# Transformer layer step with differential attention, retention and gated convolutional feed-forward

A Trainium2 kernel in Tile, and a series of changes to it. Each change is traced through the code, then its result is given.

The kernel handles 1,032 token columns (1,024 prompt tokens and 8 samples) in three segments of 344, and splits fp32 operands into high and low parts that `prod3` combines in three matmuls per contraction block. Until `closed(fixed)`, PE runs in code order: the main loop over `blocks_left` computes projections into `zT` tiles, and `tick` resumes the generators `side` (attention heads, then retention heads) and `pager` (sample attention) between matmuls. Heads wait on `seen` for their projections and, all but the last retention head, spill results to the DRAM buffers `md`, which `stage_m` loads back. After that, generators such as `norms_stage` and `finish` are interleaved with the output, feed-forward and final products, with PE no longer held to code order. Rotating slots per tag, and semaphores that the framework derives from tile accesses, order the rest, apart from the `issue_after` edges in `page`.

## The inputs

The reference program's inputs, by name, type and shape:

~~~text
x_prompt: float32 [1, 1024, 1024]
x_sample: float32 [8, 1, 1024]
state_ret: float32 [1, 8, 4, 128, 128]
cache_k: float32 [1, 80, 128, 4, 2, 64]
cache_v: float32 [1, 80, 128, 4, 128]
state_conv: float32 [1, 8, 2, 2816]
page_table: int32 [8, 8]
norm_mix_pre: float32 [1, 1024]
norm_mix_post: float32 [1, 1024]
w_in: float32 [1, 1024, 3584]
w_o: float32 [1, 1024, 1024]
lambda_q1: float32 [1, 64]
lambda_k1: float32 [1, 64]
lambda_q2: float32 [1, 64]
lambda_k2: float32 [1, 64]
subln_g: float32 [1, 128]
norm_ffn_pre: float32 [1, 1024]
norm_ffn_post: float32 [1, 1024]
w_ffn_in: float32 [1, 1024, 5632]
conv_w: float32 [1, 3, 2816]
conv_b: float32 [1, 2816]
w_ffn_out: float32 [1, 2816, 1024]
~~~

## The kernel

This version passes the check below. Parts that the changes do not touch are left out, as marked.

~~~python
import math
from contextlib import ExitStack
import concourse.bass as bass
import concourse.tile as tile
from concourse import mybir
from concourse.bass import ds
from concourse._compat import with_exitstack
F32 = mybir.dt.float32
F32R = mybir.dt.float32r
I32 = mybir.dt.int32
AF = mybir.ActivationFunctionType
ALU = mybir.AluOpType
AX = mybir.AxisListType
PS = bass.MemoryType.PSUM
DR = bass.MemoryType.DRAM
P = 128
D = 1024
T = 1024
NS = 8
TT = T + NS
SEG = TT // 3
YN = 256
YS = (TT - YN) // 2
ND = D // P
DFF = 2816
NF = DFF // P
H = 4
NPAGE = 8
NPOOL = 80
EPS = 1e-6
LAM0 = 0.8 - 0.6 * math.exp(0.0)
RSC = 128.0 ** -0.5
C_ID, C_ONE, C_KD, C_EV, C_OD, C_M8, C_SEL, C_M2, C_NH = 0, 128, 256, 260, 261, 262, 270, 302, 430
C_W = 438
def col_blocks(n):
    return [(c, min(P, n - c)) for c in range(0, n, P)]
D_RATE, E_RATE, R_RATE, K_PACE, V_PACE = 1.55, 0.85, 0.5, 1.1, 0.85
PG_BUFS, AHEAD, TAIL = 4, 2, 2
V_AHEAD, V_POOL = 3, (1,)
WARM = 11
@with_exitstack
def step_kernel(ctx: ExitStack, tc: tile.TileContext, gam, g128, xT, w_in, w_o, w_f, w_y, norms, ngb, cst, subln,
                lams, rdec, alibi, alibi_s, kpool, vpool, ptab, sret, cw, cb, sconv,
                yT, yN, rsp, rss, kT, vT, cvp, cvs):
    nc = tc.nc
    def opened(name, side="left"):
        cm = tc.tile_pool(name=name, bufs=1, side=side, reuse_waits="tile")
        return cm, cm.__enter__()
    def closed(*cms):
        for cm in cms:
            cm.__exit__(None, None, None)
    c_cm, cp = opened("consts")
    w_cm, wp = opened("weights")
    sp_cm, sp = opened("segs", "right")
    dp = ctx.enter_context(tc.tile_pool(name="spill", bufs=1, space=DR))
    qa = ctx.enter_context(tc.tile_pool(name="banks", bufs=1, space=PS))
    NB = {"mm": 2, "S": 3, "t": 2, "o": 1}
    def bank(tag, name):
        return qa.tile([P, 512], F32, tag=tag, bufs=NB[tag], name=name)
    def bank4(tag, name):
        return bank(tag, name).rearrange("p (a b) -> p a b", b=P)
    gn = cp.tile([P, 4, ND], F32, name="gn")
    nc.scalar.dma_start(gn, norms)
    ct = cp.tile([P, C_W], F32, name="ct")
    nc.scalar.dma_start(ct, cst)
    ident = ct[:, C_ID:C_ID + P]
    ones = ct[:, C_ONE:C_ONE + P]
    nh = ct[:, C_NH:C_NH + 8]
    ones_r = cp.tile([P, P], F32R, name="ones_r")
    nc.vector.tensor_copy(ones_r, ones)
    x1d = dp.tile([P, ND, TT], F32, name="x1d")
    md = [dp.tile([P, TT], F32, name=f"md{i}") for i in range(8)]
    warm = cp.tile([P, 1], F32, name="warm")
    nc.gpsimd.memset(warm, 0.0)
    nc.scalar.activation(warm, warm, AF.Exp)
    raw_dmas = []
    def load_w(src):
        raw = wp.tile([P, ND, P], F32, tag="wraw", bufs=2, name="wraw")
        raw_dmas.append(nc.sync.dma_start(raw, src).ins)
        return raw
    def split_w(raw, pl=None, tag="", parts=1, bufs=2):
        pl = pl or wp
        hi = pl.tile([P, ND, P], F32R, tag="wh" + tag, bufs=bufs, name="wh")
        lo = pl.tile([P, ND, P], F32R, tag="wl" + tag, bufs=bufs, name="wl")
        for i in range(parts):
            k = slice(i * ND // parts, (i + 1) * ND // parts)
            nc.scalar.activation(hi[:, k], raw[:, k], AF.Copy)
            nc.vector.tensor_tensor(lo[:, k], raw[:, k], hi[:, k].bitcast(F32), ALU.subtract)
        return hi, lo
    def prod3(ps, wh, wl, ah, al, order, n0, n1, first=True, last=True):
        for i, k in enumerate(order):
            nc.tensor.matmul(ps, lhsT=wh[:, k, :], rhs=ah[:, k, n0:n1], start=(first and i == 0), stop=False)
            nc.tensor.matmul(ps, lhsT=wh[:, k, :], rhs=al[:, k, n0:n1], start=False, stop=False)
            nc.tensor.matmul(ps, lhsT=wl[:, k, :], rhs=ah[:, k, n0:n1], start=False,
                             stop=(last and i == len(order) - 1))
    def rstd_1(pl, acc):
        n = acc.shape[1]
        blks = col_blocks(n)
        nb = len(blks)
        n1 = bank("t", "n1")[:, 0:nb]
        nc.vector.memset(n1[:, nb - 1:nb], 0.0)
        for b, (c, w) in enumerate(blks):
            nc.tensor.matmul(n1[0:w, b:b + 1], lhsT=acc[:, c:c + w], rhs=ones[:, 0:1], start=True, stop=True)
        ms = pl.tile([P, nb], F32, tag="ms", bufs=2, name="ms")
        nc.vector.tensor_scalar(ms, n1, 1.0 / D, EPS, ALU.mult, ALU.add)
        rr = pl.tile([P, nb], F32, tag="rr", bufs=2, name="rr")
        nc.gpsimd.tensor_tensor(rr, ms, nh[:, 0:nb], ALU.pow)
        rs = pl.tile([P, 2, nb], F32R, tag="rs", bufs=2, name="rs")
        nc.vector.tensor_copy(rs[:, 0, :], rr)
        nc.vector.tensor_tensor(rs[:, 1, :], rr, rs[:, 0, :].bitcast(F32), ALU.subtract)
        dg = pl.tile([P, 2, n], F32R, tag="dg", bufs=1, name="dg")
        for b, (c, w) in enumerate(blks):
            for i in range(2):
                nc.vector.tensor_scalar(dg[:, i, c:c + w], ident[:, 0:w], rs[:, i, b:b + 1].bitcast(F32), None,
                                        ALU.mult)
        return dg
    def rstd_2(dg):
        n = dg.shape[2]
        bc = bank("t", "bc")[:, 0:n]
        for i in range(2):
            nc.tensor.matmul(bc, lhsT=ones_r, rhs=dg[:, i, :], start=(i == 0), stop=(i == 1))
        return bc
    def new_acc(pl, bufs=1, n=SEG):
        return pl.tile([P, n], F32, tag="acc", bufs=bufs, name="acc")
    def add_sq(pl, acc, src, first, eng, dve=False, bufs=3):
        if first:
            nc.scalar.activation(acc, src, AF.Square)
        else:
            sq = pl.tile([P, acc.shape[1]], F32, tag="sq", bufs=bufs, name="sq")
            if dve:
                nc.vector.tensor_tensor(sq, src, src, ALU.mult)
            else:
                nc.scalar.activation(sq, src, AF.Square)
            eng.tensor_tensor(acc, acc, sq, ALU.add)
    fixed = tc.manual_schedule(engines={mybir.EngineType.PE})
    fixed.__enter__()
    pa_cm, pa = opened("pa")
    px_cm, px = opened("px")
    wz = px.tile([P, 512], mybir.dt.bfloat16, name="wz")
    nc.vector.memset(wz, 0.0)
    wps = bank("t", "wps")
    for _ in range(WARM):
        nc.tensor.matmul(wps, lhsT=wz[:, 0:P], rhs=wz, start=True, stop=True)
    def aux(shape=None, name="aux", dt=F32):
        return pb.tile(shape or [P, TT], dt, tag="aux", bufs=8, name=name)
    rbc = pa.tile([P, TT], F32, name="rbc")
    raws = [wp.tile([P, ND, P], F32, tag="wraw", bufs=2, name="wraw") for _ in range(2)]
    raws.append(px.tile([P, ND, P], F32, name="wraw"))
    xraw = [px.tile([P, ND, SEG], F32, name=f"xraw{s}") for s in range(3)]
# ... lines 150 to 159 left out
    zs = pa.tile([P, 28, NS], F32, name="zs")
    nc.gpsimd.memset(zs, 0.0)
    xhl, accs = [], []
    def prep_x(s):
        a = sp.tile([P, ND, SEG + 2], F32R, tag="seg", bufs=6, name="xh")
        b = sp.tile([P, ND, SEG + 2], F32R, tag="seg", bufs=6, name="xl")
        for k in range(ND):
            nc.scalar.activation(a[:, k, 0:SEG], xraw[s][:, k, :], AF.Identity, scale=gn[:, 0, k:k + 1])
            nc.vector.scalar_tensor_tensor(b[:, k, 0:SEG], xraw[s][:, k, :], gn[:, 0, k:k + 1],
                                           a[:, k, 0:SEG].bitcast(F32), ALU.mult, ALU.subtract)
        xhl.append((a, b))
    def squares_x(s):
        acc = new_acc(px)
        for k in range(ND):
            add_sq(px, acc, xraw[s][:, k, :], k == 0, nc.gpsimd, dve=(k % 4 == 3))
        return acc
    def x_rstd(s, dg):
        bc = rstd_2(dg)
        nc.vector.tensor_copy(rbc[:, s * SEG:(s + 1) * SEG], bc)
    Z = {}
    seen = set()
    def z_unit(e, s, w, ps):
        prod3(ps, *w, *xhl[s], range(ND), 0, SEG)
    def z_evac(e, s, ps):
        scale = 0.125 if 16 <= e < 20 else (RSC if 4 <= e < 8 else 1.0)
        if e not in Z:
            Z[e] = pa.tile([P, TT], F32, tag="zT", bufs=8, name="z")
        seen.add((e, s))
        z = Z[e]
        sl = slice(s * SEG, (s + 1) * SEG)
# ... lines 190 to 192 left out
        if s == 2:
            nc.gpsimd.tensor_copy(zs[:, e, :], z[:, T:TT])
            if 20 <= e < 24:
                nc.scalar.dma_start(kT[e - 20], z)
# ... lines 197 to 201 left out
    for s in range(3):
        prep_x(s)
        if s == 0:
            w3.append(split_w(raws[2], px, "x", bufs=1))
        units = [(e, s, bank(next(tags), "ps_in")[:, 0:SEG]) for e in head]
        if s == 0:
            for k in range(ND):
                for i in range(2):
                    prod3(units[i][2], *w3[i], *xhl[0], [k], 0, SEG, first=(k == 0), last=(k == ND - 1))
            z_unit(head[2], 0, w3[2], units[2][2])
            acc = squares_x(0)
        else:
            for i, (e, _, ps) in enumerate(units):
                z_unit(e, s, w3[i], ps)
                if i == 0:
                    dg = rstd_1(px, acc)
                if i == 1:
                    x_rstd(s - 1, dg)
                    for p in pend:
                        z_evac(*p)
                    pend = []
            acc = squares_x(s)
        pend += units
    w_next = split_w(load_w(w_in[17]))
    raw_next = load_w(w_in[21])
    def x_last(dg):
        x_rstd(2, dg)
        for p in pend:
            z_evac(*p)
    LATE = {}
    def tail_a():
# ... lines 233 to 237 left out
        msd = pb.tile([P, 4, NS], F32, name="msd")
# ... lines 239 to 241 left out
        ld = pa.tile([P, 2], F32, name="ld")
# ... lines 243 to 245 left out
        le = pa.tile([P, 2], F32, name="le")
        nc.scalar.activation(le, ld, AF.Exp)
        nlam = pa.tile([P, 1], F32, name="nlam")
        nc.vector.scalar_tensor_tensor(nlam, le[:, 1:2], LAM0, le[:, 0:1], ALU.subtract, ALU.subtract)
        lcol = pa.tile([P, 1], F32, name="lcol")
        nc.vector.scalar_tensor_tensor(lcol, ct[:, C_OD:C_OD + 1], nlam, ct[:, C_EV:C_EV + 1],
                                       ALU.mult, ALU.add)
        gs = pa.tile([P, 1], F32, name="gs")
        nc.scalar.dma_start(gs, subln)
    pb = pd = pk = msd = nlam = lcol = gs = None
    def m_out(name):
        return pb.tile([P, TT], F32, tag="mt", bufs=1, name=name)
    def transpose4(src, evac):
        tp = bank4("t", "tp")
        for i, a in enumerate(src):
            nc.tensor.transpose(tp[:, i, :], a, ident)
        evac(tp[:, 0:len(src), :])
    def blocks(z, g):
        return [z[:, (4 * g + i) * P:(4 * g + i + 1) * P] for i in range(4)]
    def sub_norm(on, n, c=1.0):
        ss = pa.tile([P, n], F32, tag="ss", bufs=2, name="ss")
        for i in range(n):
            sq = pb.tile([P, P], F32, tag="sqn", bufs=2, name="sqn")
            nc.scalar.activation(sq, on[:, i, :], AF.Square, accum_out=ss[:, i:i + 1])
        nc.vector.tensor_scalar(ss, ss, 1.0 / (c * c * P), EPS / (c * c), ALU.mult, ALU.add)
        rr = pa.tile([P, n], F32, tag="rrn", bufs=2, name="rrn")
        nc.gpsimd.tensor_tensor(rr, ss, nh[:, 0:n], ALU.pow)
        nc.vector.tensor_tensor(on, on, rr.unsqueeze(2).broadcast_to([P, n, P]), ALU.mult)
    ready = {}
    def diff_prep(h):
# ... lines 276 to 279 left out
        ks = [pd.tile([P, 1024], F32R, name=f"ks{m}", tag=f"ks{m}") for m in range(2)]
        qs = [pd.tile([P, 1024], F32R, name=f"qs{m}", tag=f"qs{m}") for m in range(2)]
        kl = [pd.tile([P, 1024], F32R, name="kl0", tag="kl"), aux([P, 1024], name="kl1", dt=F32R)]
# ... lines 283 to 296 left out
        ready[h] = (ks, qs, kl, bias)
    def have(*es):
        return all((e, 2) in seen for e in es)
    def diff_head(h):
# ... lines 301 to 309 left out
        A = {}
        R0 = {}
        OP = {}
        def score(i, m, w, pt):
            mn = 3e38
            for n0 in range(0, w, 512):
# ... lines 316 to 320 left out
                mo = pa.tile([P, 1], F32, tag="mn", bufs=6, name="mn")
# ... lines 322 to 325 left out
        def tr(i):
            p0, p1 = A[i]
            for j0 in range(0, i + 1, 4):
                nj = min(4, i + 1 - j0)
                transpose4([p0[:, (j0 + j) * P:(j0 + j + 1) * P] for j in range(nj)],
                           lambda tp: nc.scalar.activation(
                               p1[:, j0 * P:(j0 + nj) * P].rearrange("p (a b) -> p a b", b=P), tp, AF.Copy))
        def av_mm(i):
            g, il = divmod(i, 4)
            if il == 0:
                OP[g] = bank4("o", "ops")
            _, at = A.pop(i)
            for j in range(i + 1):
                nc.tensor.matmul(OP[g][:, il, :], lhsT=at[:, j * P:(j + 1) * P], rhs=vn[:, j, :],
                                 start=(j == 0), stop=(j == i))
        def post1(g):
            on = pb.tile([P, 4, P], F32, tag="on", bufs=1, name="on")
            nc.vector.tensor_tensor(on, OP.pop(g), R0[g].unsqueeze(2).broadcast_to([P, 4, P]), ALU.mult)
            sub_norm(on, 4, 1.0 - LAM0)
            return on
        def post2(g, on):
            transpose4([on[:, i, :] for i in range(4)],
                       lambda tp: nc.scalar.activation(
                           mt[:, 512 * g:512 * g + 512].rearrange("p (a b) -> p a b", b=P), tp,
                           AF.Identity, scale=gs))
        on = None
        mt = m_out("mtd")
        for i in range(10):
            w = (i + 1) * P
            if i < 8:
                if i % 4 == 0:
                    R0[i // 4] = pa.tile([P, 4], F32, tag="r0", bufs=2, name="r0")
                sm = pa.tile([P, 2], F32, tag="sm", bufs=4, name="sm")
# ... lines 359 to 379 left out
            if i < 8:
                p0, p1 = pm_
                rs = pa.tile([P, 2], F32, tag="rs", bufs=4, name="rs")
                nc.vector.reciprocal(rs, sm)
                nc.vector.tensor_copy(R0[i // 4][:, i % 4:i % 4 + 1], rs[:, 0:1])
                cf = pa.tile([P, 1], F32, tag="cf", bufs=4, name="cf")
# ... lines 386 to 394 left out
    PR = {}
    def pr_tile(shape, name, dt=F32, **kw):
        return PR["pool"].tile(shape, dt, name=name, **kw)
    def sample_attention():
        ptt = pk.tile([1, NS * NPAGE], I32, name="ptt")
# ... lines 400 to 403 left out
        q8 = pk.tile([NS, 512], F32, tag="qb", bufs=2, name="q8")
        nc.scalar.activation(q8, q_ps[0:NS, :], AF.Copy)
        q8d = dp.tile([NS, 512], F32, name="q8d")
        nc.sync.dma_start(q8d, q8)
        sc = pk.tile([P, NPAGE, H, 32], F32, tag="sc", name="sc")
        nc.gpsimd.memset(sc, 0.0)
        pz = pk.tile([P, H, 32], F32, tag="s5", bufs=3, name="pz")
        nc.gpsimd.memset(pz, 0.0)
        vd = pk.tile([P, H, 32], F32, tag="s5", bufs=3, name="vd")
        nc.gpsimd.memset(vd, 0.0)
        ez = pk.tile([P, 40], F32, name="ez")
# ... lines 415 to 417 left out
        def page(i):
            src = kpool if i < NS * NPAGE else vpool
            i %= NS * NPAGE
            with ExitStack() as es:
                if not page_dmas:
                    es.enter_context(tc.issue_after(raw_dmas[6]))
                if len(page_dmas) >= 8:
                    es.enter_context(tc.issue_after(page_dmas[-8]))
                reg = nc.sync.value_load(ptt[0:1, i:i + 1], min_val=0, max_val=NPOOL - 1)
            pg = pk.tile([P, H, P], F32, name="pg", tag="pg", bufs=PG_BUFS)
            page_dmas.append(nc.sync.dma_start(pg, src[ds(reg, 1)].rearrange("a p h e -> (a p) h e")).ins)
            return pg
        def qrow(b):
            qb = pk.tile([P, 512], F32, tag="qb", bufs=2, name="qb")
            nc.sync.dma_start(qb, q8d[b:b + 1, :].broadcast_to([P, 512]))
            return qb
# ... lines 434 to 436 left out
        def get(ahead):
            while len(pages) < ahead + 1 and todo:
                pages.append(page(todo.pop(0)))
            return pages.pop(0)
# ... lines 441 to 443 left out
        def reduce_page(kp, b, p):
            nc.vector.tensor_reduce(sc[:, p, :, 2 * b:2 * b + 2], kp.rearrange("p h (m e) -> p h m e", m=2),
                                    AX.X, ALU.add)
# ... lines 447 to 465 left out
        for g in range(2):
# ... lines 467 to 469 left out
            bis = pk.tile([P, 512], F32, tag="qb", bufs=2, name="bis")
            nc.sync.dma_start(bis, alibi_s[:, 512 * g:512 * g + 512])
            mo = pa.tile([P, 1], F32, tag="mn", bufs=6, name="mna")
# ... lines 473 to 479 left out
        sv = pk.tile([P, 8], F32, name="sv")
# ... lines 481 to 489 left out
        selc = pk.tile([P, 32], F32, name="selc")
        nc.vector.tensor_scalar(selc, ct[:, C_SEL:C_SEL + 32], cfs, None, ALU.mult)
        dx = pk.tile([P, 128], F32, tag="s5", bufs=3, name="dx")
# ... lines 493 to 500 left out
        at = pk.tile([P, NPAGE, NS, H], F32, name="at")
# ... lines 502 to 505 left out
        vx = pk.tile([P, P], F32, tag="s5", bufs=3, name="vx")
# ... lines 507 to 509 left out
        on_s = pk.tile([P, 1, P], F32, tag="s5", bufs=3, name="on_s")
# ... lines 511 to 525 left out
        for b0 in range(0, NS, 2):
            accs_v = [pk.tile([P, H, P], F32, tag="qb", bufs=2, name="acc_v") for _ in range(2)]
            for p in range(NPAGE):
                for i, acc in enumerate(accs_v):
                    b = b0 + i
                    vp = get(V_AHEAD)
                    if i in V_POOL:
                        a = at[:, p, b, :].unsqueeze(2).broadcast_to([P, H, P])
                        nc.gpsimd.tensor_tensor(vp if p else acc, vp, a, ALU.mult)
                        if p:
                            nc.gpsimd.tensor_tensor(acc, acc, vp, ALU.add)
                    else:
                        for h in range(H):
                            a = at[:, p, b, h:h + 1]
                            if p == 0:
                                nc.vector.tensor_scalar(acc[:, h, :], vp[:, h, :], a, None, ALU.mult)
                            else:
                                nc.vector.scalar_tensor_tensor(acc[:, h, :], vp[:, h, :], a, acc[:, h, :],
                                                               ALU.mult, ALU.add)
# ... lines 545 to 553 left out
        tps2 = bank("t", "tps2")[:, 0:P]
        nc.tensor.transpose(tps2, on_s[:, 0, :], ident)
        nc.vector.tensor_scalar(msd,
                                tps2.rearrange("p (a b) -> p a b", b=32)[:, :, 0:NS], gs, None, ALU.mult)
    def ret_head(h):
# ... lines 559 to 566 left out
        for g in range(2):
            aps = bank4("S", "aps")
            for i in range(4):
                c = slice((4 * g + i) * P, (4 * g + i + 1) * P)
                nc.tensor.matmul(aps[:, i, :], lhsT=zk[:, c], rhs=zq[:, c], start=True, stop=True)
            nc.vector.tensor_tensor(att[:, 4 * g:4 * g + 4, :], aps, rd[:, 0:1, :].broadcast_to([P, 4, P]),
                                    ALU.mult)
            yield
        for g in range(2):
            transpose4(blocks(zv, g), lambda tp: nc.scalar.activation(vn[:, 4 * g:4 * g + 4, :], tp, AF.Copy))
            yield
        for g in range(2):
            transpose4(blocks(zk, g), lambda tp: nc.scalar.activation(
                kn[:, 4 * g:4 * g + 4, :], tp, AF.Identity, scale=ct[:, C_KD + h:C_KD + h + 1]))
            yield
        nc.gpsimd.tensor_tensor(qd, qd, rd[:, 1:2, :].broadcast_to([P, 8, P]), ALU.mult)
        yield
        st = aux([P, 8, P], name="st")
        for g in range(2):
            kvp = bank4("S", "kvp")
            for i in range(4):
                c = 4 * g + i
                nc.tensor.matmul(kvp[:, i, :], lhsT=kn[:, c, :], rhs=vn[:, c, :], start=True, stop=True)
            for i in range(4):
                c = 4 * g + i
                if c == 0:
                    nc.vector.tensor_copy(st[:, 0, :], kvp[:, 0, :])
                else:
                    nc.vector.scalar_tensor_tensor(st[:, c, :], st[:, c - 1, :], g128[h], kvp[:, i, :],
                                                   ALU.mult, ALU.add)
            yield
        nc.scalar.dma_start(rsp[h], st[:, 7, :])
        qs, ks, vs = zs[:, h, :], zs[:, 4 + h, :], zs[:, 8 + h, :]
        q8 = PR["q8"]
        for j in range(2):
            nc.vector.tensor_scalar(q8[:, 4 * j:4 * j + 4, j], qs[:, 4 * j:4 * j + 4], gam[h], None, ALU.mult)
        sb_ps = bank("t", "sb_ps")[:, 0:P]
# ... lines 604 to 612 left out
        tb = bank("t", "tb")
        nc.tensor.transpose(tb[:, 384:512], sb, ident)
        nc.tensor.matmul(tb[:, 8:16], lhsT=ones, rhs=sm8[:, 1, :], start=True, stop=True)
        for j, e in enumerate((4 + h, 8 + h)):
            for g in range(3):
                nc.tensor.matmul(tb[32 * g:32 * g + 32, P + j * P:P + j * P + P],
                                 lhsT=zs[:, e:e + 4, :].rearrange("p a b -> p (a b)"), rhs=ident,
                                 start=True, stop=True)
        kv8 = pr_tile([96, 2, P], "kv8", dt=F32R, tag="kv8", bufs=1)
# ... lines 622 to 625 left out
        vdg = aux([96, 8, P], name="vdg", dt=F32R)
        nc.vector.tensor_tensor(vdg, kv8[:, 1:2, :].bitcast(F32).broadcast_to([96, 8, P]),
                                ct[0:96, C_M8:C_M8 + 8].unsqueeze(2).broadcast_to([96, 8, P]), ALU.mult)
        nc.vector.tensor_tensor(sm8[:, 2, :], tb[:, 8:16], vs, ALU.mult)
        nc.vector.tensor_tensor(sm8[:, 2, :].rearrange("p (j g) -> p j g", j=2),
# ... lines 631 to 635 left out
        for g in range(2):
# ... lines 637 to 644 left out
            yield
        while (12 + h, 2) not in seen:
            yield
        zg = Z.pop(12 + h)
# ... lines 649 to 651 left out
        nc.vector.tensor_scalar(m8[:, 0, :], t2, 1.0 / P, EPS, ALU.mult, ALU.add)
        nc.gpsimd.tensor_tensor(m8[:, 1, :], m8[:, 0, :], nh[:, 0:NS], ALU.pow)
        for g in range(2):
            sps = bank4("S", "snp")
# ... lines 656 to 668 left out
        if h < H - 1:
            nc.sync.dma_start(md[h], mt)
        else:
            PR["last"] = mt
        yield
    def sides():
        for h in range(H):
            while not have(16 + h, 20 + h, 24 + h):
                idle.append(h)
                yield
            yield from diff_head(h)
        closed(LATE["pd"])
        PR["cm"], PR["pool"] = opened("pr")
        PR["q8"] = pr_tile([P, NS, 32], "q8")
        nc.gpsimd.memset(PR["q8"], 0.0)
        for h in range(H):
            while not have(h, 4 + h, 8 + h):
                idle.append(4 + h)
                yield
            yield from ret_head(h)
    def stage_m(s, ks):
        n = SEG if s < 2 or ks[0] < 4 else SEG - NS
        ms = PR["pool"].tile([P, 4, SEG], F32, tag="ms", bufs=2, name="ms")
        for i, k in enumerate(ks):
            nc.sync.dma_start(ms[:, i, 0:n], md[k][:, s * SEG:s * SEG + n])
        return ms
    idle = []
    side = sides()
    credit = pages_due = 0.0
    def tick(e):
        nonlocal credit, pages_due
        credit += D_RATE if e >= 16 else (E_RATE if "pool" not in PR else R_RATE)
        while credit >= 1.0:
            next(side, None)
            credit -= 1.0
        if "pager" in PR:
            pages_due += V_PACE if "v" in PR else K_PACE
            while pages_due >= 1:
                pages_due -= 1
                if next(PR["pager"], 0) == 0:
                    del PR["pager"]
                    break
    blocks_left = [17, 21, 25, 18, 22, 26, 19, 23, 27] + \
        [e for h in range(H) for e in (4 + h, h, 8 + h, 12 + h)]
    done = 3
    for n, e in enumerate(blocks_left):
        w = w_next
        w_next = split_w(raw_next)
        nxt = n + 2 - len(blocks_left)
        raw_next = load_w(w_in[blocks_left[n + 2]] if nxt < 0 else w_o[nxt])
        if nxt == 1:
            early = stage_m(0, [4, 5, 6, 7])
        for s in range(3):
            ps = bank(("mm", "mm", "S" if "pool" in PR else "mm")[s], "ps_in")[:, 0:SEG]
            for ks in ((0, 1, 2), (3, 4, 5), (6, 7)):
                prod3(ps, *w, *xhl[s], ks, 0, SEG, first=(ks[0] == 0), last=(ks[-1] == ND - 1))
                if n or s == 2:
                    tick(e)
            if n == 0 and s == 0:
                dg = rstd_1(px, acc)
            if n == 0 and s == 1:
                x_last(dg)
                closed(px_cm)
                tail_a()
            z_evac(e, s, ps)
            if e == 19 and s == 2:
                PR["pager"] = sample_attention()
        done += 1
    order = [4, 5, 6, 7, 0, 1, 2, 3]
    closed(fixed)
    mhl = [[sp.tile([P, ND, SEG + 2], F32R, tag="seg", bufs=6, name=n) for n in ("mh", "ml")] for _ in range(3)]
    def split_m(s, src, k0, nk, c0=0, n=SEG):
        a, b = mhl[s]
        o = (slice(None), slice(k0, k0 + nk), slice(c0, c0 + n))
        nc.scalar.activation(a[o], src, AF.Copy)
        nc.vector.tensor_tensor(b[o], src, a[o].bitcast(F32), ALU.subtract)
    def split_last(s):
        split_m(s, PR["last"][:, s * SEG:(s + 1) * SEG].unsqueeze(1), 3, 1)
    first = {}
    for s in range(2):
        if s == 0:
            ms = early
            split_m(0, ms, 4, 4)
        else:
            split_m(1, stage_m(1, [4, 5, 6, 7]), 4, 4)
        split_m(s, stage_m(s, [0, 1, 2])[:, 0:3], 0, 3)
        if s == 0:
            w2 = [w_next, split_w(raw_next)]
        for d in range(2):
# ... lines 758 to 760 left out
            for _ in range(TAIL):
                next(side, None)
    while next(side, 1) != 1:
        pass
    while "pager" in PR:
        if next(PR["pager"], 0) == 0:
            del PR["pager"]
    split_last(0)
    split_last(1)
# ... lines 770 to 773 left out
    split_last(2)
    closed(LATE["pk"], PR["cm"], LATE["pb"], pa_cm)
    wo_cm, wo = opened("wo")
    ft_cm, ft = opened("ft", "right")
    pw_cm, pw = opened("pw", "right")
    hh, hl = [], []
    def norms_stage(s, acc, mix):
        yield
        dg = rstd_1(pw, acc)
        yield
        yield
        bc = rstd_2(dg)
        x1 = pw.tile([P, ND, SEG], F32, tag="x1", name="x1")
        nc.sync.dma_start(x1, xT[s])
        acc2 = new_acc(pw, 2)
        for d in range(ND):
            nc.vector.tensor_tensor(mix[d], mix[d], bc, ALU.mult)
            (nc.vector if d % 2 else nc.gpsimd).tensor_tensor(x1[:, d, :], x1[:, d, :], mix[d], ALU.add)
            add_sq(pw, acc2, x1[:, d, :], d == 0, nc.vector)
            if d % 2:
                yield
        nc.scalar.dma_start(x1d[:, :, s * SEG:(s + 1) * SEG], x1)
        yield
        yield
        yield
        dg = rstd_1(pw, acc2)
        yield
        yield
        bc = rstd_2(dg)
        a = sp.tile([P, ND, SEG + 2], F32R, tag="seg", bufs=6, name="hh")
        b = sp.tile([P, ND, SEG + 2], F32R, tag="seg", bufs=6, name="hl")
        if s == 0:
            zt = pw.tile([P, ND, 2], F32, name="zt")
            nc.gpsimd.memset(zt, 0.0)
            nc.vector.tensor_copy(a[:, :, 0:2], zt)
            nc.vector.tensor_copy(b[:, :, 0:2], zt)
        else:
            nc.vector.tensor_copy(a[:, :, 0:2], hh[-1][:, :, SEG:SEG + 2].bitcast(F32))
            nc.vector.tensor_copy(b[:, :, 0:2], hl[-1][:, :, SEG:SEG + 2].bitcast(F32))
        for d in range(ND):
            t = pw.tile([P, SEG], F32, tag="sq", bufs=3, name="ht")
            nc.vector.scalar_tensor_tensor(t, x1[:, d, :], gn[:, 2, d:d + 1], bc, ALU.mult, ALU.mult)
            nc.scalar.activation(a[:, d, 2:SEG + 2], t, AF.Copy)
            nc.vector.tensor_tensor(b[:, d, 2:SEG + 2], t, a[:, d, 2:SEG + 2].bitcast(F32), ALU.subtract)
            if d % 2 and d < ND - 1:
                yield
        hh.append(a)
        hl.append(b)
        yield
    chain = None
    rot = 0
    w_all = [*w2, split_w(load_w(w_o[2]), wo, "o", bufs=6)]
    for s in range(3):
# ... lines 827 to 829 left out
        for d in range(ND):
            if (d, s) in first:
                w, ps = first[d, s]
                prod3(ps, *w, mh, ml, order[7:], 0, SEG, first=False)
            else:
                w = w_all[d]
                if s == 0 and d < ND - 1:
                    w_all.append(split_w(load_w(w_o[d + 1]), wo, "o", bufs=6))
                ps = bank(("mm", "S", "S", "mm", "S")[rot % 5], "ps_o")[:, 0:SEG]
                rot += 1
                prod3(ps, *w, mh, ml, order, 0, SEG)
            mx = pw.tile([P, SEG], F32, tag="mix", bufs=8, name="mix")
            nc.scalar.activation(mx, ps, AF.Identity, scale=gn[:, 1, d:d + 1])
            mix.append(mx)
            add_sq(pw, acc, ps, d == 0, nc.gpsimd)
            if chain is not None and (d, s) not in first:
                next(chain, None)
                next(chain, None)
        if chain is not None:
            for _ in chain:
                pass
        chain = norms_stage(s, acc, mix)
    cwt = ft.tile([P, NF, 3], F32, name="cwt")
    nc.scalar.dma_start(cwt, cw)
    cbt = ft.tile([P, NF], F32, name="cbt")
    nc.scalar.dma_start(cbt, cb)
    sct = ft.tile([P, NF, NS, 2], F32, name="sct")
    nc.scalar.dma_start(sct, sconv)
    gsm = ft.tile([P, NF, NS], F32, name="gsm")
    usm = ft.tile([P, NF, NS], F32, name="usm")
    cpt = ft.tile([P, NF, 2], F32, name="cpt")
    def bank_f(name):
        nonlocal rot
        rot += 1
        return bank(("mm", "S", "S", "mm", "S", "o")[rot % 6], name)
    def ffn_in(j, s, wg, wu):
# ... lines 866 to 871 left out
        c = ft.tile([P, SEG], F32, tag="c", bufs=3, name="c")
# ... lines 873 to 883 left out
    def wpair(j):
        where = (ft, "2") if j % 2 else (None, "")
        return split_w(load_w(w_f[j]), *where), split_w(load_w(w_f[NF + j]), *where)
    def ffn_samples():
        sc1 = ft.tile([P, NF, NS], F32, name="sc1")
        sc2 = ft.tile([P, NF, NS], F32, name="sc2")
        wb = lambda i: cwt[:, :, i:i + 1].broadcast_to([P, NF, NS])
        nc.vector.tensor_tensor(sc1, gsm, wb(2), ALU.mult)
        nc.vector.tensor_tensor(sc2, sct[:, :, :, 1], wb(1), ALU.mult)
        nc.vector.tensor_tensor(sc1, sc1, sc2, ALU.add)
        nc.vector.tensor_tensor(sc2, sct[:, :, :, 0], wb(0), ALU.mult)
        nc.vector.tensor_tensor(sc1, sc1, sc2, ALU.add)
        nc.vector.tensor_tensor(sc1, sc1, cbt.unsqueeze(2).broadcast_to([P, NF, NS]), ALU.add)
        nc.scalar.activation(sc1, sc1, AF.Gelu_apprx_tanh)
        nc.vector.tensor_tensor(av[2][:, :, SEG - NS:SEG], sc1, usm, ALU.mult)
        nc.gpsimd.tensor_copy(sct[:, :, :, 0], sct[:, :, :, 1])
        nc.gpsimd.tensor_copy(sct[:, :, :, 1], gsm)
        nc.scalar.dma_start(cvs, sct)
        nc.scalar.dma_start(cvp, cpt)
    closed(wo_cm)
    f1_cm, f1 = opened("f1")
    a01 = f1.tile([P, NF, 2 * SEG], F32, name="a01")
# ... lines 906 to 912 left out
    for _ in chain:
        pass
    closed(pw_cm)
    f2_cm, f2 = opened("f2")
    a2 = f2.tile([P, NF, SEG], F32, name="a2")
    av.append(a2)
    for _ in ffn_in(0, 2, *wj[0]):
        pass
# ... lines 921 to 923 left out
    for j in range(2, NF):
        w = w_next
        if j < NF - 1:
            w_next = wpair(j + 1)
        for s in ((0, 1, 2) if j < NF - 1 else (2, 0, 1)):
            for _ in ffn_in(j, s, *w):
                pass
            if j == NF - 1 and s == 2:
                ffn_samples()
    closed(ft_cm, sp_cm)
    py_cm, py = opened("py", "right")
    def finish(part, acc, fv, x1):
        dg = rstd_1(py, acc)
        yield
        bc = rstd_2(dg)
        bs = py.tile([P, YS], F32, tag="bs", name="bs")
        nc.scalar.activation(bs, bc, AF.Copy)
        yield
        for d in range(ND):
            nc.vector.tensor_tensor(fv[:, d, :], fv[:, d, :], bs, ALU.mult)
            nc.gpsimd.tensor_tensor(x1[:, d, :], x1[:, d, :], fv[:, d, :], ALU.add)
            nc.sync.dma_start(yT[part, :, d, :], x1[:, d, :])
            yield
    def split_y(raw, pl=None, bufs=2):
        pl = pl or wp
        wh = pl.tile([P, 2, 512], F32R, tag="wh", bufs=bufs, name="wyh")
        wl = pl.tile([P, 2, 512], F32R, tag="wl", bufs=bufs, name="wyl")
        nc.scalar.activation(wh, raw, AF.Copy)
        nc.vector.tensor_tensor(wl, raw, wh.bitcast(F32), ALU.subtract)
        return wh, wl
    def split_a(n, srcs):
        ah = py.tile([P, n], F32R, tag="ah", bufs=4, name="ah")
        al = py.tile([P, n], F32R, tag="al", bufs=4, name="al")
        c = 0
        for src in srcs:
            o = slice(c, c + src.shape[1])
            c += src.shape[1]
            nc.scalar.activation(ah[:, o], src, AF.Copy)
            nc.vector.tensor_tensor(al[:, o], src, ah[:, o].bitcast(F32), ALU.subtract)
        return ah, al
    def load_t(part, g, f):
        raw = wp.tile([P, 2, 512], F32, tag="wraw", bufs=2, name="wyraw")
        nc.sync.dma_start(raw, w_y[g, f // 2])
        src = lambda i: ([a01[:, i, 0:YS]] if part == 0 else [a01[:, i, YS:2 * SEG], a2[:, i, YN:SEG]])
        return (*split_y(raw), [split_a(YS, src(f + i)) for i in range(2)])
    def load_n(f):
        pl, bufs = (py, 1) if f % 3 == 1 else (wp, 2)
        raw = pl.tile([P, 2, 512], F32, tag="wraw", bufs=bufs, name="wyraw")
        nc.sync.dma_start(raw, w_y[:, f // 2, :, f % 2].rearrange("g p c -> p g c"))
        return (*split_y(raw, pl, bufs), split_a(YN, [a2[:, f, 0:YN]]))
    loads = iter([(load_t, (p, g, f)) for p in range(2) for g in range(2) for f in range(0, NF, 2)]
                 + [(load_n, (f,)) for f in range(NF)])
    def load_next():
        f, args = next(loads, (None, None))
        return f(*args) if f else None
    chain = None
    y_next = load_next()
    for part in range(2):
        x1 = py.tile([P, ND, YS], F32, tag="x1", bufs=2, name="x1y")
        if part == 0:
            nc.sync.dma_start(x1, x1d[:, :, 0:YS])
        else:
            nc.sync.dma_start(x1[:, :, 0:2 * SEG - YS], x1d[:, :, YS:2 * SEG])
            nc.sync.dma_start(x1[:, :, 2 * SEG - YS:YS], x1d[:, :, 2 * SEG + YN:TT])
        fv = py.tile([P, ND, YS], F32, tag="fv", bufs=2, name="fv")
        acc = new_acc(py, 2, YS)
        for g in range(2):
            pss = [bank(t, "ps_y")[:, 0:YS] for t in (("S", "S", "mm", "mm"), ("S", "o", "t", "mm"))[g]]
            def step(f, i, d, wh, wl, ah, al):
                w = slice(d * P, d * P + P)
                nc.tensor.matmul(pss[d], lhsT=wh[:, i, w], rhs=ah, start=(f == 0), stop=False)
                nc.tensor.matmul(pss[d], lhsT=wh[:, i, w], rhs=al, start=False, stop=False)
                nc.tensor.matmul(pss[d], lhsT=wl[:, i, w], rhs=ah, start=False, stop=(f == NF - 1))
# ... lines 997 to 1019 left out
    gb = py.tile([P, D], F32, name="gb")
    nc.sync.dma_start(gb, ngb)
    xt = py.tile([P, ND, YN], F32, tag="x1", bufs=2, name="xt")
    nc.sync.dma_start(xt, x1d[:, :, 2 * SEG:2 * SEG + YN])
    xn = py.tile([P, 2, D], F32, tag="x1", bufs=2, name="xn")
    fn = py.tile([P, 2, D], F32, tag="fv", bufs=2, name="fn")
    sn = py.tile([P, 2, 4], F32, name="sn")
    psn = [[bank(t, "ps_n") for t in ts] for ts in (("S", "S"), ("mm", "o"))]
    def step_n(f, b, c, wh, wl, ah, al):
        t = slice(b * P, b * P + P)
        nc.tensor.matmul(psn[b][c], lhsT=ah[:, t], rhs=wh[:, c], start=(f == 0), stop=False)
        nc.tensor.matmul(psn[b][c], lhsT=ah[:, t], rhs=wl[:, c], start=False, stop=False)
        nc.tensor.matmul(psn[b][c], lhsT=al[:, t], rhs=wh[:, c], start=False, stop=(f == NF - 1))
# ... lines 1033 to 1051 left out
    for b in range(2):
        for c in range(2):
# ... lines 1054 to 1056 left out
            sq = py.tile([P, 512], F32, tag="sq", bufs=2, name="sqy")
# ... lines 1058 to 1109 left out
def kernel(**inputs):
# ... lines 1111 to 1118 left out
    def cols(v):
        return v.reshape(-1, P).T
    def blk(w):
        kk, n = w.shape
        return w.reshape(kk // P, P, n // P, P).transpose(2, 1, 0, 3)
# ... lines 1124 to 1149 left out
    for n, v in ins.items():
        v = np.ascontiguousarray(v)
        arrays["in_" + n] = v
        args.append(nc.dram_tensor("in_" + n, v.shape, _mybir.dt.from_np(v.dtype), kind="ExternalInput").ap())
    for n, shape in outs.items():
        args.append(nc.dram_tensor("out_" + n, shape, _mybir.dt.float32, kind="ExternalOutput").ap())
# ... lines 1156 to 1171 left out
~~~

## The check

Each version is built for the chip and then run in the instruction-level simulator with its race detector on. The run must end, and the outputs must be finite and agree with the reference within bounds. A version can fail by a data race (a PSUM bank conflict among them), a semaphore race, a deadlock, NaN or inf, wrong values, a read of memory that it has not written, or a refusal by the build. The simulator fills memory that was never written with NaN and refuses most reads of bytes that still belong to an earlier tile. Tile gives a tile its slot at its first write; tiles of one tag take their slots in the order in which the code first writes them, while other ready work may be reordered; a deadlock over slots is found when the kernel is built.

## Change 1, to the kernel above

This one passes the check and is taken as given; a later change starts from it.

~~~diff
--- before.py
+++ after.py
@@ -108,12 +108,11 @@
         rs = pl.tile([P, 2, nb], F32R, tag="rs", bufs=2, name="rs")
         nc.vector.tensor_copy(rs[:, 0, :], rr)
         nc.vector.tensor_tensor(rs[:, 1, :], rr, rs[:, 0, :].bitcast(F32), ALU.subtract)
-        dg = pl.tile([P, 2, n], F32R, tag="dg", bufs=1, name="dg")
-        for b, (c, w) in enumerate(blks):
-            for i in range(2):
-                nc.vector.tensor_scalar(dg[:, i, c:c + w], ident[:, 0:w], rs[:, i, b:b + 1].bitcast(F32), None,
-                                        ALU.mult)
-        return dg
+        dg = pl.tile([P, 2 * nb, P], F32R, tag="dg", bufs=1, name="dg")
+        nc.vector.tensor_tensor(dg, ident.unsqueeze(1).broadcast_to([P, 2 * nb, P]),
+                                rs.bitcast(F32).rearrange("p a b -> p (a b)").unsqueeze(2)
+                                .broadcast_to([P, 2 * nb, P]), ALU.mult)
+        return dg.rearrange("p (a b) c -> p a (b c)", a=2)[:, :, 0:n]
     def rstd_2(dg):
         n = dg.shape[2]
         bc = bank("t", "bc")[:, 0:n]
@@ -782,6 +781,7 @@
         dg = rstd_1(pw, acc)
         yield
         yield
+        yield
         bc = rstd_2(dg)
         x1 = pw.tile([P, ND, SEG], F32, tag="x1", name="x1")
         nc.sync.dma_start(x1, xT[s])
@@ -797,6 +797,7 @@
         yield
         yield
         dg = rstd_1(pw, acc2)
+        yield
         yield
         yield
         bc = rstd_2(dg)
@@ -933,7 +934,9 @@
     closed(ft_cm, sp_cm)
     py_cm, py = opened("py", "right")
     def finish(part, acc, fv, x1):
+        yield
         dg = rstd_1(py, acc)
+        yield
         yield
         bc = rstd_2(dg)
         bs = py.tile([P, YS], F32, tag="bs", name="bs")
@@ -942,7 +945,7 @@
         for d in range(ND):
             nc.vector.tensor_tensor(fv[:, d, :], fv[:, d, :], bs, ALU.mult)
             nc.gpsimd.tensor_tensor(x1[:, d, :], x1[:, d, :], fv[:, d, :], ALU.add)
-            nc.sync.dma_start(yT[part, :, d, :], x1[:, d, :])
+            nc.gpsimd.dma_start(yT[part, :, d, :], x1[:, d, :])
             yield
     def split_y(raw, pl=None, bufs=2):
         pl = pl or wp
~~~

## Change 2, to the kernel above

~~~diff
--- before.py
+++ after.py
@@ -209,12 +209,10 @@
                 for i in range(2):
                     prod3(units[i][2], *w3[i], *xhl[0], [k], 0, SEG, first=(k == 0), last=(k == ND - 1))
             z_unit(head[2], 0, w3[2], units[2][2])
-            acc = squares_x(0)
+            dg = rstd_1(px, squares_x(0))
         else:
             for i, (e, _, ps) in enumerate(units):
                 z_unit(e, s, w3[i], ps)
-                if i == 0:
-                    dg = rstd_1(px, acc)
                 if i == 1:
                     x_rstd(s - 1, dg)
                     for p in pend:
~~~

The change calls `rstd_1` on segment 0's squares right after that segment's products and drops the call inside the later segments' unit loop. Two things are to be checked: whether the PE matmuls of `rstd_1`, in their new place, wait on nothing that needs later PE work, and whether the `dg` given to `x_rstd(s - 1, dg)` comes from segment `s - 1` in every pass.

The three `n1` matmuls of `rstd_1` read `acc`, which `squares_x(0)` builds from `xraw[0]` on ScalarE, VectorE and GpSimd. In PE order they follow the segment's own products, and VectorE empties their bank into `ms`. They need no later PE work.

`x_rstd(s - 1, dg)` runs in passes `s = 1` and `s = 2`, and `dg` is now assigned once before both, from segment 0. In pass 1 `x_rstd(0, dg)` gets the right factors. That pass ends with `acc = squares_x(1)`, but nothing turns this `acc` into a `dg`. Pass 2 calls `x_rstd(1, dg)` with segment 0's diagonals, then rebinds `acc` to `squares_x(2)`, which the main loop's `rstd_1(px, acc)` uses for `x_last`.

So `rbc[:, 344:688]` repeats the factors of tokens 0 to 343. `prep_x` scales by `gn` alone, so the norm enters the projections only through `rbc`. The projections of tokens 344 to 687 carry other tokens' norms, and the outputs built on them are finite but wrong.

Verdict: it gives wrong values.

Result: the version gave wrong values.

~~~text
output 0 (1, 1024, 1024): relative error 5.222e-02 (under 2e-2 is asked for); farthest at (0, 511, 899): -1.9386351108551025 for -5.527488708496094
output 1 (8, 1, 1024): relative error 2.786e-06 (under 2e-2 is asked for); farthest at (0, 0, 87): -2.1428942680358887 for -2.1429708003997803
output 2 (1, 1, 4, 128, 128): relative error 1.016e-02 (under 2e-2 is asked for); farthest at (0, 0, 3, 51, 35): 0.6560838222503662 for 0.7173433899879456
output 3 (1, 8, 4, 128, 128): relative error 1.313e-07 (under 2e-2 is asked for); farthest at (0, 3, 0, 52, 10): -1.963151216506958 for -1.9631500244140625
output 4 (1, 1, 1024, 4, 2, 64): relative error 1.746e-02 (under 2e-2 is asked for); farthest at (0, 0, 638, 2, 1, 23): -2.947817087173462 for -3.239135265350342
[cut]
~~~

## Change 3, on top of change 1

~~~diff
--- before.py
+++ after.py
@@ -799,7 +799,6 @@
         dg = rstd_1(pw, acc2)
         yield
         yield
-        yield
         bc = rstd_2(dg)
         a = sp.tile([P, ND, SEG + 2], F32R, tag="seg", bufs=6, name="hh")
         b = sp.tile([P, ND, SEG + 2], F32R, tag="seg", bufs=6, name="hl")
@@ -934,9 +933,7 @@
     closed(ft_cm, sp_cm)
     py_cm, py = opened("py", "right")
     def finish(part, acc, fv, x1):
-        yield
         dg = rstd_1(py, acc)
-        yield
         yield
         bc = rstd_2(dg)
         bs = py.tile([P, YS], F32, tag="bs", name="bs")
@@ -945,7 +942,7 @@
         for d in range(ND):
             nc.vector.tensor_tensor(fv[:, d, :], fv[:, d, :], bs, ALU.mult)
             nc.gpsimd.tensor_tensor(x1[:, d, :], x1[:, d, :], fv[:, d, :], ALU.add)
-            nc.gpsimd.dma_start(yT[part, :, d, :], x1[:, d, :])
+            nc.sync.dma_start(yT[part, :, d, :], x1[:, d, :])
             yield
     def split_y(raw, pl=None, bufs=2):
         pl = pl or wp
~~~

The change removes one yield from `norms_stage` and two from `finish`, and issues the `yT` stores from `nc.sync` again. Two things are to be checked: whether the earlier `rstd_1` and `rstd_2` calls still obtain `t` banks and the single `dg` slot without a circular wait, and whether the `nc.sync` stores from `x1` can finish before `xt` and `xn` take its slots, without blocking the loads they depend on.

In `norms_stage` each `rstd_1` is followed by its own `rstd_2` before the next `rstd_1`, and `for _ in chain:` empties one stage before `chain = norms_stage(s, acc, mix)` makes another. The second `dg` waits for the two `bc` matmuls that read the first, and these stand earlier in the code. `n1` leaves its `t` bank at `ms`, and `bc` at its VectorE reads. In `finish`, `bs` copies `bc` out at once. A group of `ps_y` tiles takes one `t` bank at most, so the other serves `n1` and `bc` in turn. `closed(fixed)` has ended PE's fixed order, so these calls need not stand behind a product that waits for a bank.

The `x1` tag of `py` has two slots, written in order by part 0, part 1, `xt` and `xn`. A part's slot is released only when its eight stores have completed, whichever queue issues them. Store `d` needs `bs`, hence `acc` of its own part, and that part's `x1`, whose loads come earlier in the code. None of those loads waits for `xt` or `xn`, so no circle forms.

Verdict: it passes the check.

Result: the version passed the check.

## Change 4, to the kernel above

~~~diff
--- before.py
+++ after.py
@@ -578,7 +578,6 @@
         for g in range(2):
             transpose4(blocks(zk, g), lambda tp: nc.scalar.activation(
                 kn[:, 4 * g:4 * g + 4, :], tp, AF.Identity, scale=ct[:, C_KD + h:C_KD + h + 1]))
-            yield
         nc.gpsimd.tensor_tensor(qd, qd, rd[:, 1:2, :].broadcast_to([P, 8, P]), ALU.mult)
         yield
         st = aux([P, 8, P], name="st")
@@ -594,7 +593,6 @@
                 else:
                     nc.vector.scalar_tensor_tensor(st[:, c, :], st[:, c - 1, :], g128[h], kvp[:, i, :],
                                                    ALU.mult, ALU.add)
-            yield
         nc.scalar.dma_start(rsp[h], st[:, 7, :])
         qs, ks, vs = zs[:, h, :], zs[:, 4 + h, :], zs[:, 8 + h, :]
         q8 = PR["q8"]
~~~

The change removes the yields after each `kn` transpose group and each `kvp` group in `ret_head`, so each resumption of `side` there issues more work. Two things are to be checked: whether the `t` and `S` banks rotate without a circular wait when these groups stand together in the fixed PE order, and whether `side`, advancing faster, still finds every tile and slot it needs from the main loop.

Each `kn` group takes one of two `t` banks, fills it with four transposes and is emptied by one ScalarE activation. Each `kvp` group takes one of three `S` banks and is emptied by VectorE into `st`. Those readers stand earlier in the code than the next group's first write, so two adjacent groups rotate. In the fixed order the main loop's `ps_in` for `s == 2` is the `S` bank left open across `tick`, which follows each of its three `prod3` calls. It is one bank, and two remain.

With four yields fewer, a head reaches each later line after no more `next(side, None)` calls, and the rate is already `R_RATE`, because `PR["pool"]` is open and block 27, for which `diff_head(3)` waits, is the last with `e >= 16`. So the reads that free `zT` slots and the stores to `md` only move earlier against the main loop. Nothing is read too soon: `have(h, 4 + h, 8 + h)` and `while (12 + h, 2) not in seen:` hold `side` until `z_evac` has been called for those blocks, and `tick` never runs inside `z_evac`.

Verdict: it passes the check.

Result: the version passed the check.
